# A change to a kernel

A Trainium2 kernel in raw Bass. Each change is traced through the code before it is run; then its result is given, and at the end why.

## The inputs

From the reference program:

~~~python
D_MODEL = 1024
BATCH = 1
SEQ = 512
DEPTH = 1
NSA_HEADS = 8
NSA_KV_GROUPS = 2
NSA_HPG = NSA_HEADS // NSA_KV_GROUPS
NSA_HEAD_DIM = 64
CMP_BLOCK = 32
CMP_STRIDE = 16
CMP_HIDDEN = 256
SLC_BLOCK = 64
SLC_COUNT = 16
WINDOW = 512
Q_BLOCK = 128
ROPE_THETA = 500000.0
ROPE_DIM = NSA_HEAD_DIM // 4
RET_HEADS = 4
RET_HEAD_DIM = 128
RET_CHUNK = 128
RET_ROT_BASE = 10000.0
MLP_HIDDEN = 4 * D_MODEL
NORM_EPS = 1e-6
NEG = -1e30
BIG = 1e30
NSA_Q_W = NSA_HEADS * NSA_HEAD_DIM
NSA_KV_W = NSA_KV_GROUPS * NSA_HEAD_DIM
RET_W = RET_HEADS * RET_HEAD_DIM
IN_SIZES = (NSA_Q_W, NSA_KV_W, NSA_KV_W, NSA_KV_W, NSA_KV_W, NSA_KV_W, NSA_KV_W, 3 * NSA_HEADS,
            RET_W, RET_W, RET_W, RET_W, D_MODEL, D_MODEL)
IN_WIDTH = sum(IN_SIZES)
CHUNK = 64
HEAD_DIM = 64
FOX_HEADS = 8
DSA_HEADS = 8
IDX_HEADS = 8
IDX_DIM = 32
TOPK_MAX = 256
ROPE_FRACTION = 4
D_FF = 2816
N_SUBLAYERS = 3
FOX_WIDTH = FOX_HEADS * HEAD_DIM
DSA_WIDTH = DSA_HEADS * HEAD_DIM
D_IN = sum(IN_SIZES_2)
def setup_inputs(seed=0):
    out = dict(first_inputs(seed))
    for name, value in second_inputs(seed + 1).items():
        if name != "x":
            out[name + "_2"] = value
    return out
def setup_inputs(seed=0):
    import zlib
    import numpy as np
    out = dict(_drawn_inputs(seed))
    spreads = {}
    factors = {'norm_mix': 3.777,
     'cmp_pos_k': 8.0,
     'cmp_pos_v': 3.876,
     'norm_mlp': 3.072,
     'norm_final': 2.802,
     'ada_b_2': 3.493,
     'norm_g_2': 4.241,
     'fox_f_bias_2': 64.0,
     'fox_qk_g_2': 8.0,
     'dsa_qk_g_2': 8.0}
    for name, (base, spread) in spreads.items():
        noise = np.random.default_rng([zlib.crc32(name.encode()), seed]).standard_normal(out[name].shape)
        drawn = base * np.exp(spread * noise) if base else spread * noise
        out[name] = jnp.asarray(drawn.astype(out[name].dtype))
    for name, factor in factors.items():
        out[name] = (out[name] * factor).astype(out[name].dtype)
    return out
~~~

## The kernel

This version passes the check below. Parts that the changes do not touch are left out, as marked.

~~~python
import math
from contextlib import ExitStack
import numpy as np
import concourse.bass as bass
from concourse import mybir
F32 = mybir.dt.float32
F32R = mybir.dt.float32r
I32 = mybir.dt.int32
ALU = mybir.AluOpType
ACT = mybir.ActivationFunctionType
AX = mybir.AxisListType.X
P = 128
S = 512
NT = S // P
# ... lines 15 to 17 left out
SLOTS = 4
# ... lines 19 to 24 left out
W1 = dict(q=0, kc=512, vc=640, ks=768, vs=896, kw=1024, vw=1152, gates=1280, rq=1304, rk=1816, rv=2328, rg=2840,
          ga=3352, gb=4376)
W2 = dict(fq=0, fk=512, fv=1024, ff=1536, dq=1544, dk=2056, dv=2120, iq=2184, ik=2440, iw=2472, ga=2480, gb=3504)
MLP_H = 4096
# ... lines 29 to 40 stand in the diff
    at, n = {}, 0
    for name, count in (("nsa", 10), ("rq", 4), ("cmpk", 4), ("rk", 4), ("cmpv", 4), ("rvg", 8), ("mixb1", 12), ("mixa1", 12), ("out1", 8),
                        ("up0", 16), ("down0", 16), ("up1", 16), ("down1", 16),
                        ("f1up0", 24), ("f1down0", 12), ("f1up1", 20), ("f1down1", 10),
                        ("fox", 8), ("dsa", 11), ("mixa2", 12), ("mixb2", 12), ("out2", 8),
                        ("f2up0", 24), ("f2down0", 12), ("f2up1", 20), ("f2down1", 10)):
        at[name] = n
        n += count
    return at, n
AT, N_SLABS = weight_stream()
def proj_blocks():
    rope = lambda t, i, trig, perm, scale=1.0: ("rope", t, i, trig, perm, scale)
    nsa = [("B", W1["q"] + 128 * b, 256, True, [rope("qT", 2 * b + c, 0, C_PN, 0.125) for c in range(2)]) for b in range(2)]
# ... lines 54 to 56 left out
    rq = [("B", W1["rq"] + 256 * b, 128, False, [rope("rqT", 2 * b + c, 1, C_PR) for c in range(2)]) for b in range(2)]
    rk = [("B", W1["rk"] + 256 * b, 128, False,
# ... lines 59 to 64 left out
    dsa = [("K", W2["dk"], 0, False, [("normrope", "dkT", 0, 3, 0, C_PN), rope("ikT", 0, 1, C_PI)])]
# ... lines 66 to 68 left out
    dsa += [("A", W2["fv"] + 256 * b, 128, ("fv", 256 * b)) for b in range(2)]
    return nsa, rq, rk, rvg, fox, dsa
def plan_projection(blocks):
    chunks, per_block = [], []
    for n, b in enumerate(blocks):
        mine = []
        if b[0] in "BK":
            for c in b[4]:
                if c[0] in ("rope", "norm", "normrope"):
                    mine.append(len(chunks))
                    chunks.append(c)
        per_block.append(mine)
# ... lines 81 to 90 stand in the diff
    with ExitStack() as ctx:
        def sem(name):
            return ctx.enter_context(nc.semaphore(name))
        base = 16512
        used = [base]
        def sb(name, shape, dt=F32, at=None):
            size = int(np.prod(shape[1:])) * 4
            if at is None:
                at = used[0]
                used[0] += (size + 31) // 32 * 32
                assert used[0] <= 229344, used[0]
            return nc.alloc_sbuf_tensor_at(name, list(shape), dt, offset=at)
# ... lines 103 to 115 left out
        rqT, rkT, qT, srg, kvT, rv = (t4(n, a) for n, a in (("rqT", 0), ("rkT", 8), ("qT", 16), ("srg", 24),
# ... lines 117 to 152 left out
        trig = sb("trig", [P, 2, 2, S])
        cst = sb("cst", [P, C_END])
# ... lines 155 to 159 left out
        st = sb("st", [P, 4, S])
        tmp = sb("tmp", [P, 4, S])
        rstd = sb("rstd", [P, S])
        gtil, gsq, gfin = sb("gtil", [P, 8]), sb("gsq", [P, 8]), sb("gfin", [P, 8])
        early, root = sb("early", [P, 8]), sb("root", [P, 6, NT])
        hidrow = rstd[:, :].rearrange("p (v n) -> p v n", v=2)
        narrowT = rstd
        Pb = sb("Pb", [P, 2, S])
        posi = sb("posi", [P, S], I32, used[0])
        PT = sb("PT", [P, 2, S])
        SQ = [Pb[:, 0, :], Pb[:, 1, :], PT[:, 0, :], PT[:, 1, :]]
# ... lines 171 to 189 left out
        BUF = dict(rqT=rqT, rkT=rkT, qT=qT, srg=srg, kvT=kvT, rv=rv, vrow=vrow, fqT=fqT, fkT=fkT, dqT=dqT, fv=fv,
                   iqT=iqT, ikT=ikT, dkT=dkT)
        ps = ctx.enter_context(nc.psum_tensor("ps", [P, 8, S], F32))
        col = lambda c, n=1: cst[:, c:c + n]
# ... lines 194 to 198 left out
        w_landed = [sem(f"w_landed{i}") for i in range(SLOTS)]
        w_hi = sem("w_hi")
        w_split = sem("w_split")
        w_used = sem("w_used")
        ld_x = [sem(f"ld_x{t}") for t in range(NT)]
        ld_rest, ld_misc = sem("ld_rest"), sem("ld_misc")
        x_summed = sem("x_summed")
        ld_cst, ld_rows, ld_pos, ld_dmat, ld_w2 =  (sem(n) for n in ("ld_cst", "ld_rows", "ld_pos",
                                                                          "ld_dmat", "ld_w2"))
        ld_wsm = sem("ld_wsm")
        wsm_hi, wsm_ready = sem("wsm_hi"), sem("wsm_ready")
        x_turned, x_ready = sem("x_turned"), sem("x_ready")
        vec_turned, vec_ready, vec_scaled = sem("vec_turned"), sem("vec_ready"), sem("vec_scaled")
        cond_sig, cond_ready = sem("cond_sig"), sem("cond_ready")
        ada_landed = [sem(f"ada_landed{i}") for i in range(ADA_SLOTS)]
        mod_added, mod_turned, mod_summed = (sem(n) for n in ("mod_added", "mod_turned", "mod_summed"))
        trig_arg, trig_ready = sem("trig_arg"), sem("trig_ready")
        n_add, n_rcp, n_all = sem("n_add"), sem("n_rcp"), sem("n_all")
        lt_sq, lt_add, lt_sum, lt_root, lt_rcp, lt_all = (sem(n) for n in ("lt_sq", "lt_add", "lt_sum", "lt_root", "lt_rcp", "lt_all"))
        gf_sq, root_ready, dn_scaled = sem("gf_sq"), sem("root_ready"), sem("dn_scaled")
        n_sq, n_sum, n_root, n_t, n_hi, h_ready = (sem(n) for n in ("n_sq", "n_sum", "n_root", "n_t", "n_hi", "h_ready"))
        dve = sem("dve_chain")
# ... lines 221 to 226 stand in the diff
            sem(n) for n in ("cm_shift", "cm_blk", "cm_sig", "cm_hid", "cm_turn", "cm_hidT", "cm_out", "cm_done"))
        f_z, f_e, f_l, f_scan, f_copied, f_hi, f_ready = (sem(n) for n in ("f_z", "f_e", "f_l", "f_scan",
                                                                            "f_copied", "f_hi", "f_ready"))
        ix_mm, ix_relu, ix_acc = sem("ix_mm"), sem("ix_relu"), sem("ix_acc")
        mx_ready, ix_sel = sem("mx_ready"), sem("ix_sel")
        dn_done = sem("dn_done")
        up_mm, up_relu, up_t, up_hi, up_ready = (sem(n) for n in ("up_mm", "up_relu", "up_t", "up_hi", "up_ready"))
        ff_g, ff_u, ff_sig, ff_m1, ff_m2, ff_hi, ff_ready = (sem(n) for n in ("ff_g", "ff_u", "ff_sig", "ff_m1", "ff_m2",
                                                                              "ff_hi", "ff_ready"))
        y_turned, y_ready, y_stored = sem("y_turned"), sem("y_ready"), sem("y_stored")
        BL = dict(zip(("nsa", "rq", "rk", "rvg", "fox", "dsa"), proj_blocks()))
        PLAN = {name: plan_projection(b) for name, b in BL.items()}
        G0, P0, R0, SL0 = {}, {}, {}, {}
        g = p = r = sl = 0
        n_out = {"A": 4, "G": 2, "B": 2, "K": 6}
        for name, blocks in BL.items():
# ... lines 243 to 249 left out
        post_event, last_event = {}, {}
# ... lines 251 to 259 left out
        for name in BL:
            for v in range(len(PLAN[name][0])):
                SLOT_FREE[name, v] = slot_event.get(v % 4, -1) + 1
# ... lines 263 to 265 left out
        for name in BL:
            for turn in PLAN[name][1]:
                for kind, v in turn:
                    if kind == "ms":
# ... lines 270 to 275 stand in the diff
        for name, blocks in BL.items():
            g, s = G0[name], AT[name]
            for b in blocks:
                s += {"A": 2, "B": 2, "K": 1, "G": 0}[b[0]]
                for x in range(n_out[b[0]]):
                    if b[0] != "G" and x == {"A": 3, "B": 1, "K": 3}[b[0]]:
# ... lines 282 to 293 left out
        SHIFT = {3: mod[:, 0:8], 4: mod[:, 24:32], 5: mod[:, 48:56]}
# ... lines 295 to 311 left out
        SELECTED = [0, 0, 4, 12, 20, 27, 34, 40, 46, 57, 68, 78, 88, 96, 102, 102, 102, 102, 102]
        at_qk, at_max, at_exp, at_nrm, at_tr, at_pt, at_pv, at_hi, at_done = (
            {ph: sem(f"{ph}_{w}") for ph in ("nsa", "fd")} for w in ("qk", "max", "exp", "nrm", "tr", "pt", "pv", "hi", "done"))
# ... lines 315 to 332 left out
        def _(sp):
            def load(s, src, after=None):
                slot = AT_SLOT(s)
# ... lines 336 to 340 left out
                if len(src.shape) == 4:
                    for g in range(2):
                        dst = raw[:, slot, :].rearrange("p (k g n) -> p k g n", k=src.shape[1], g=2)[:, :, g, :]
                        sp.dma_start(dst, src[:, :, g, :]).then_inc(w_landed[slot], 16)
                    return
                for a in (0, 64):
                    dst = raw[a:a + 64, slot, :]
                    if len(src.shape) == 3:
                        dst = dst.rearrange("p (k n) -> p k n", k=src.shape[1])
# ... lines 350 to 370 left out
            def load_rows(name, w, k0):
                s0 = AT[name]
                K = DOWN_K[name]
# ... lines 374 to 450 left out
        def _(pool):
            def low(s, i=None):
                slot = s % SLOTS
# ... lines 454 to 483 left out
        def _(pe):
# ... lines 485 to 497 left out
            def norm(n):
# ... lines 499 to 515 left out
            def idle(n, count):
# ... lines 517 to 519 left out
                hi, _ = slab(s, 8)
# ... lines 521 to 527 left out
            def spread(n, bank):
                for t in range(NT):
                    mm = pe.matmul(ps[:, bank, t * P:t * P + P], root[:, n, t:t + 1].broadcast_to([P, P]), ident,
# ... lines 531 to 534 left out
                token_sums(LATE[e][7], 6, True, True).then_inc(lt_sum, 1)
            def late_spread(e):
                pe.wait_ge(lt_rcp, e + 1)
                spread(1 + e, 7).then_inc(lt_all, 1)
# ... lines 539 to 550 stand in the diff
                for n in range(len(blocks) + 2):
                    if n < len(blocks):
                        b = blocks[n]
                        if b[0] == "B":
# ... lines 555 to 590 left out
                        elif b[0] == "G":
# ... lines 592 to 597 left out
                            pe.wait_ge(pj_ev, g + 1)
# ... lines 599 to 604 left out
                        else:
# ... lines 606 to 618 left out
                            pe.wait_ge(pj_ev, g)
                            for rowsrc in (dkrow, ikrow):
                                bk = bank(g)
                                for t in range(NT):
                                    mm = pe.transpose(ps[:, bk, t * P:t * P + P], rowsrc[:, t, :], ident)
                                mm.then_inc(pj_mm, 1)
# ... lines 625 to 647 stand in the diff
            def retention():
                def pv(x):
                    h, j = x // NT, x % NT
# ... lines 651 to 653 left out
                    pe.matmul(ps[:, 3 + h % 2, j * P:S], rv[:, j, h * P:h * P + P], tmp[:, x % 4, 0:S - j * P],
                              start=j == 0, stop=j == NT - 1).then_inc(rt_pv, 1)
                pe.wait_ge(pj_dve, PEND["rvg"])
                pe.wait_ge(pj_ev, GEND["rvg"])
# ... lines 658 to 666 left out
                    if x % NT == 2 and 6 <= x:
                        head_sum(x // NT - 1)
            def compress_hidden(kv):
# ... lines 670 to 675 stand in the diff
                    hi, lo = slab(s)
                    for k in range(4):
                        kk = 4 * q + k
# ... lines 679 to 681 left out
            def compress_out():
                pe.wait_ge(cm_hid, 2)
                pe.wait_ge(ld_w2, 32)
                pe.wait_ge(pj_dve, PEND["rvg"])
                for kv in range(2):
                    for hc in range(2):
                        at = (2 * kv + hc) * 64
# ... lines 689 to 743 left out
            def nsa_attention():
# ... lines 745 to 754 left out
                def turn(u, j):
# ... lines 756 to 842 left out
            def fd_attention():
                def score_pair(u, p):
                    kind, i, cc = UNITS2[u]
# ... lines 846 to 863 left out
                def turn(u, j):
# ... lines 865 to 874 left out
                def values(u, j):
                    kind, i, cc = UNITS2[u]
# ... lines 877 to 959 left out
            def up(h):
                s0, u0 = AT[f"up{h}"], 16 * h
                def blocks(i, first=False, before=()):
                    for b in range(2):
                        for q in range(2):
# ... lines 965 to 969 left out
                            for x in range(8):
                                opening = first and h == 0 and b == 0
                                c, k = (x % 2, x // 2) if opening else (x // 4, x % 4)
                                ch, kk = 2 * b + c, 4 * q + k
# ... lines 974 to 986 left out
                turn = lambda b: lambda: turn_modulation(b)
                turns = ({2: {1: turn(0)}, 3: {0: lambda: late_sum(0), 3: lambda: (turn_modulation(1), late_spread(0))}},
# ... lines 989 to 991 left out
            def ffn_up(f, h, hn):
# ... lines 993 to 995 left out
                def blocks(i, first=False, before=()):
# ... lines 997 to 1020 left out
                if f == 0 and h == 0:
                    turn = lambda b: lambda: turn_modulation(b)
                    turns = {0: {3: turn(5)}, 1: {3: turn(6)}, 3: {0: lambda: late_sum(1), 3: turn(7)},
# ... lines 1024 to 1097 left out
        def _(sc):
            def high(s, i=None, per=SLOTS):
                if i is None and s >= N_SLABS:
                    return
                slot = s % SLOTS
# ... lines 1103 to 1122 left out
            def norm(n, late=()):
# ... lines 1124 to 1159 left out
                for m in range(KD):
# ... lines 1161 to 1163 left out
                    if n in SHIFT:
                        sc.activation(hhi[:, m, :], st[:, 2 + m % 2, :], ACT.Identity,
                                      bias=SHIFT[n][:, m:m + 1]).then_inc(n_hi, 1)
                    else:
                        sc.activation(hhi[:, m, :], st[:, 2 + m % 2, :], ACT.Copy).then_inc(n_hi, 1)
            def plain_highs(n, late):
                for m in range(KD):
                    sc.wait_ge(x_ready, X_BEFORE_NORM[n] + m + 1)
                    sc.activation(hhi[:, m, :], xT[:, m, :], ACT.Identity, scale=GAIN[n][:, m:m + 1]).then_inc(n_hi, 1)
                for s in late:
                    high(s)
# ... lines 1175 to 1184 stand in the diff
                        hooks[n]()
                    if n < len(BL[name]):
                        b = BL[name][n]
                        if b[0] == "K":
                            sc.wait_ge(pj_ev, GEND["fox"])
                            sc.activation(ikrow.rearrange("p t (a d) -> p t a d", a=4),
                                          rowS[:, :, 8:40].unsqueeze(2).broadcast_to([P, NT, 4, 32]), ACT.Copy)
                            for t in range(NT):
                                sc.wait_ge(*OUT_DONE[g])
                                sc.activation(dvrow[:, t, :], ps[:, g % 4, 64:128], ACT.Copy)
                                sc.activation(dkrow[:, t, :].rearrange("p (a d) -> p a d", a=2),
                                              ps[:, g % 4, 0:64].unsqueeze(1).broadcast_to([P, 2, 64]), ACT.Copy)\
                                  .then_inc(pj_ev, 1)
                                g += 1
                        for c in (b[4] if b[0] in "BK" else ()):
                            sc.wait_ge(*OUT_DONE[g])
                            o = ps[:, g % 4, :]
                            if c[0] == "copy":
                                sc.activation(BUF[c[1]][:, c[2], :], o, ACT.Copy).then_inc(pj_ev, 1)
# ... lines 1204 to 1209 stand in the diff
                            else:
                                if SLOT_FREE[name, v]:
                                    sc.wait_ge(pj_dve, SLOT_FREE[name, v])
                                scale = c[5] if c[0] == "rope" else 1.0
                                a = sc.activation(st[:, v % 4, :], o, ACT.Copy, scale=scale)
                                if c[0] != "rope":
                                    if msq >= 4:
                                        sc.wait_ge(pj_dve, MS_EVENT[msq - 4] + 1)
# ... lines 1218 to 1223 stand in the diff
                            for t in range(NT):
                                sc.wait_ge(*OUT_DONE[g])
                                sc.activation(BUF[b[3][0]][:, t, b[3][1]:b[3][1] + 256], ps[:, g % 4, 0:256], ACT.Copy)\
                                  .then_inc(pj_ev, 1)
                                g += 1
                        if b[0] == "G":
                            w = b[1]
                            sc.wait_ge(*OUT_DONE[g])
                            sc.activation(narrowT[0:w, :], ps[0:w, g % 4, :], ACT.Copy).then_inc(pj_ev, 1)
                            sc.wait_ge(*OUT_DONE[g + 1])
                            rows_of = ps[:, (g + 1) % 4, 0:NT * w].rearrange("p (t n) -> p t n", t=NT)
                            if b[2] == "gates":
                                sc.activation(gates[:, :, :], rows_of, ACT.Sigmoid).then_inc(pj_ev, 1)
# ... lines 1237 to 1248 stand in the diff
                            s += 1
            def retention_high(h):
                sc.wait_ge(rt_o, h + 1)
                sc.activation(O1["b"][0][:, h, :], rkT[:, h, :], ACT.Copy).then_inc(rt_hi, 1)
            def retention():
                for h in range(4):
                    sc.wait_ge(rt_pv, 4 * h + 4)
                    sc.activation(rkT[:, h, :], ps[:, 3 + h % 2, :], ACT.Copy)
                    sc.activation(SQ[h], ps[:, 3 + h % 2, :], ACT.Square).then_inc(rt_ev, 1)
                    sc.wait_ge(rt_sum, h + 1)
                    sc.activation(SQ[h], ps[:, 3 + h % 2, :], ACT.Sqrt, bias=col(C_EPS)).then_inc(rt_root, 1)
            def shift_dmas(kv):
# ... lines 1261 to 1264 left out
            def nsa_attention():
                def exponentials(u, p):
                    for g in range(2):
                        h = 2 * p + g
                        x = 4 * u + h
                        sc.wait_ge(at_max["nsa"], x + 1)
                        if u >= 3 and h == 0:
                            sc.wait_ge(at_tr["nsa"], TURNS1[u - 2])
                        sc.activation(P3[u % 3][:, h, 0:WIDTH1[u]], ps[:, x % 3, 0:WIDTH1[u]], ACT.Exp, scale=-1.0,
                                      bias=nmax[:, u % 4, h:h + 1], accum_out=ssum[:, u % 4, h:h + 1]).then_inc(at_exp["nsa"], 1)
                def copy_turned(u, j):
                    t, nk = TURNS1[u] + j, min(P, WIDTH1[u])
                    sc.wait_ge(at_tr["nsa"], t + 1)
                    if t >= 4:
                        sc.wait_ge(at_pv["nsa"], t - 3)
                    else:
                        sc.wait_ge(rt_m, t + 1)
                    sc.activation(SQ[t % 4][0:nk, :], ps[0:nk, 3 + t % 2, :], ACT.Copy).then_inc(at_pt["nsa"], 1)
# ... lines 1283 to 1324 left out
            def fd_attention():
                def exponentials(u, p):
                    n = BLOCKS2[u] * P
                    for g in range(2):
# ... lines 1329 to 1333 left out
                        sc.activation(P3[u % 3][:, h, 0:n], ps[:, x % 3, 0:n], ACT.Exp, scale=-1.0,
                                      bias=nmax[:, u % 4, h:h + 1], accum_out=ssum[:, u % 4, h:h + 1]).then_inc(at_exp["fd"], 1)
# ... lines 1336 to 1421 left out
            def ffn_up(f, h):
                u0 = 22 * f + 12 * h
                def chunks(i, units=(0, 0)):
                    at = lambda c, k: i * 2 + (u0 + c + k)
# ... lines 1426 to 1466 left out
            with nc.allow_non_contiguous_dma(reason="9 narrow columns"):
                sc.dma_start(cst[:, C_MISC:C_END], T["consts"][:, C_MISC:C_END]).then_inc(ld_misc, 16)
            vectors = [(V_MIX, T["norm_mix"][0]), (V_MLP, T["norm_mlp"][0]), (V_FINAL, T["norm_final"]),
                       (V_G2, T["norm_g_2"][0].rearrange("s d -> (s d)")), (V_C, T["c_2"][0]), (V_ADAB, T["ada_b_2"][0])]
            for at, v in vectors:
                n = v.shape[0] // P
                sc.dma_start(rows[at:at + n, 0:P], v.rearrange("(r p) -> r p", p=P)).then_inc(ld_rows, 16)
            for at, v in ((V2_PEK, T["cmp_pos_k"][0]), (V2_PEV, T["cmp_pos_v"][0])):
                sc.dma_start(rows[at:at + CMP_S, P:2 * P], v.rearrange("(s l) d -> s (l d)", l=2)).then_inc(ld_rows, 16)
            for at, v in ((V2_FQ, T["fox_qk_g_2"][0]), (V2_DQ, T["dsa_qk_g_2"][0])):
                for half in range(2):
                    sc.dma_start(rows[at:at + 2, P + 64 * half:P + 64 * half + 64], v).then_inc(ld_rows, 16)
            sc.dma_start(foxb[:, :], T["fox_f_bias_2"][0].rearrange("(h a) -> h a", a=1)).then_inc(ld_rows, 16)
            sc.dma_start(posi[:, :], T["positions"].broadcast_to([P, S])).then_inc(ld_pos, 16)
            sc.dma_start(cst[:, C_HD128:C_MISC], T["consts"][:, C_HD128:C_MISC]).then_inc(ld_rest, 16)
# ... lines 1482 to 1494 left out
                        sc.wait_ge(mod_added, u - ADA_SLOTS + 1)
                    sc.dma_start(ada_slot(u), ada[k * P:(k + 1) * P, b * D:(b + 1) * D])\
                      .then_inc(ada_landed[u % ADA_SLOTS], 16)
# ... lines 1498 to 1504 stand in the diff
                    high(AT[name] + SLOTS + q)
                sc.wait_ge(w_used, AT[name] + 4)
                sc.activation(hidrow[0:62, kv, :], ps[0:62, 0, 0:256], ACT.Sigmoid).then_inc(cm_sig, 1)
            projection("nsa", {2: lambda: [sines((tb, 0)) for tb in range(2)]})
            sc.wait_ge(pj_dve, PEND["nsa"])
            sc.wait_ge(pj_ev, GEND["nsa"])
            shift_dmas(0)
            projection("rq")
# ... lines 1513 to 1523 left out
            sc.wait_ge(pj_ev, GEND["nsa"])
# ... lines 1525 to 1561 left out
        def _(v_):
            ve = v_
            chain = [0]
            def link(ins):
                chain[0] += 1
                ins.then_inc(dve, 1)
                ve.wait_ge(dve, chain[0])
# ... lines 1569 to 1572 left out
            def norm(n):
# ... lines 1574 to 1600 left out
            def add_squares(n, m):
# ... lines 1602 to 1605 left out
                ve.tensor_tensor(SQUARES[m], SQUARES[m - 1], SQUARES[m], ALU.add).then_inc(n_add, 1)
# ... lines 1607 to 1610 left out
            def late_add(e, m):
# ... lines 1612 to 1614 left out
                ve.tensor_tensor(LATE[e][m], LATE[e][m - 1], LATE[e][m], ALU.add).then_inc(lt_add, 1)
            def late_root(e):
# ... lines 1617 to 1621 left out
                ve.reciprocal(root[:, 1 + e, :], root[:, 1 + e, :]).then_inc(lt_rcp, 1)
# ... lines 1623 to 1627 left out
            def trig_tables(b):
                ve.wait_ge(ld_pos, 16 * (b + 1))
                ve.wait_ge(ld_misc, 16)
# ... lines 1631 to 1636 stand in the diff
                for tb in range(2):
                    link(ve.tensor_scalar(ang, posf, col(C_INV + 2 * b + tb), None, ALU.mult))
                    for f in range(2):
                        r = trig[:, tb, f, :]
                        link(ve.tensor_scalar(k, ang, 1 / (2 * math.pi), 0.25 if f == 0 else 0.0, ALU.mult, ALU.add))
                        link(ve.tensor_scalar(k, k, MAGIC, MAGIC, ALU.add, ALU.subtract))
                        link(ve.scalar_tensor_tensor(out=r, in0=k, scalar=-c1, in1=ang, op0=ALU.mult, op1=ALU.add))
                        link(ve.scalar_tensor_tensor(out=r, in0=k, scalar=-c2, in1=r, op0=ALU.mult, op1=ALU.add))
                        link(ve.scalar_tensor_tensor(out=r, in0=k, scalar=-c3, in1=r, op0=ALU.mult, op1=ALU.add))
                        link(ve.tensor_scalar(r, r, math.pi / 2 if f == 0 else 0.0, 3.1415925, ALU.add, ALU.min))
                        ve.tensor_scalar(r, r, -3.1415925, None, ALU.max).then_inc(trig_arg, 1)
            def projection(name, table_base, hooks={}):
# ... lines 1649 to 1668 stand in the diff
                            r = SQ[root % 4]
                            ve.wait_ge(pj_root, root + 1)
                            link(ve.reciprocal(r, r))
                            dst = BUF[c[1]][:, c[2], :] if c[0] == "norm" else st[:, v % 4, :]
                            gc = QKG[c[3]]
                            ve.scalar_tensor_tensor(out=dst, in0=st[:, v % 4, :], scalar=vec2[:, gc:gc + 1], in1=r,
# ... lines 1675 to 1692 stand in the diff
                x = 0
                for h in range(4):
                    for j in range(NT):
# ... lines 1696 to 1699 left out
                        ve.tensor_tensor(tmp[:, x % 4, 0:n], ps[:, x % 3, 0:n], dmat[:, h, 0:n], ALU.mult).then_inc(rt_sd, 1)
                        x += 1
                retention_root(0)
            def retention_root(h):
                ve.wait_ge(rt_root, h + 1)
                ve.reciprocal(SQ[h], SQ[h]).then_inc(rt_rcp, 1)
            def compress_blocks(kv):
                ve.wait_ge(cm_shift, 64 * (kv + 1))
# ... lines 1708 to 1719 left out
            def compress_hidden(kv):
                ve.wait_ge(cm_sig, kv + 1)
                ve.tensor_tensor(hidrow[0:62, kv, :], ps[0:62, 0, 0:256], hidrow[0:62, kv, :], ALU.mult).then_inc(cm_hid, 1)
# ... lines 1723 to 1801 left out
            def fd_attention():
                def maxima(u, p):
                    for g in range(2):
# ... lines 1805 to 1808 left out
                        kind, i, cc = UNITS2[u]
# ... lines 1810 to 1839 left out
                for r in range(n + 2):
                    if r >= 4 and r % 2 == 0:
                        outputs(r // 2 - 2)
                    half = (SELECTED[r] + SELECTED[r + 1]) // 2
# ... lines 1844 to 1880 left out
            def index_sums(u):
# ... lines 1882 to 1885 left out
                for a, h in enumerate(heads):
# ... lines 1887 to 1889 left out
                    else:
                        ve.wait_ge(ix_acc, SUMS[u] + a)
                        ins = ve.scalar_tensor_tensor(out=w, in0=r, scalar=iw, in1=w, op0=ALU.mult, op1=ALU.add)
# ... lines 1893 to 1926 left out
            def modulation(start, end):
                for u in range(start, end):
# ... lines 1929 to 1935 left out
                    else:
                        ve.wait_ge(mod_added, u)
                        ins = ve.scalar_tensor_tensor(out=total, in0=w, scalar=c, in1=total, op0=ALU.mult, op1=ALU.add)
# ... lines 1939 to 1957 left out
            def up(h):
                counts, unit = ((MOD_UP0, 0), (MOD_UP1, 32))[h]
                sums = ({8: 0, 15: 1}, {2: 2, 6: 3, 15: 4})[h]
                for n in range(16):
                    c, at = n % 4, 16 * h + n + 1
# ... lines 1963 to 1979 left out
            def ffn_up(f, h):
                u0 = 22 * f + 12 * h
                def chunks(i, first=False):
                    at = lambda c: i * 2 + (u0 + c + 1)
# ... lines 1984 to 2074 left out
            norm(5)
            ffn(1, mod[:, 64:72])
def constants():
    c = np.zeros((P, C_END), np.float32)
    r = np.arange(P)
    c[:, C_ID:C_ID + P] = np.eye(P)
# ... lines 2081 to 2094 stand in the diff
        t = i * P + r
        end = 16 * np.arange(N_CMP) + 31
        c[:, C_CMP + 32 * i:C_CMP + 32 * i + N_CMP] = np.where(end[None, :] <= t[:, None], 0.0, NEG)
        c[:, C_AV + i] = t >= 31
    f32 = np.float32
    def inverse(base, rot):
        return np.exp(f32(-math.log(base)) * np.arange(rot // 2, dtype=f32) * f32(2.0) / f32(rot))
    def inverse2(rot):
        return (500000.0 ** (-np.arange(0, rot, 2, dtype=f32) / f32(rot)).astype(np.float64)).astype(f32)
    for n, (inv, width) in enumerate(((inverse(500000.0, 16), 64), (inverse(10000.0, 128), 128), (inverse2(16), 64),
                                      (inverse2(8), 32))):
        half = len(inv)
# ... lines 2107 to 2134 left out
~~~

## The check

Each version is built for the chip and then run in the instruction-level simulator with its race detector on. The run must end, and the outputs must be finite and agree with the reference within bounds. A version can fail by a data race, a semaphore race, a deadlock, NaN or inf, wrong values, a read of memory that it has not written, or a refusal by the build. The simulator fills memory that was never written with NaN and refuses most reads of bytes that still belong to an earlier tile. The race detector takes semaphore waits and drains, with what follows from them, as order. Queue order serves between TensorE's matmuls and transposes, except in the row-tile case below; on another engine it does not order a compute instruction's write after an earlier compute instruction's read, whatever the distance. It also counts as data races, when nothing orders them, two engines on one PSUM bank and 32-partition quadrant, reads included; two matmuls from different row tiles of one tiling mode into one bank and quadrant; and two Pool instructions in which different Q7 cores both read or both write the same 16 partitions, the cores being counted from each operand's start partition. A wait on an engine's compute instruction covers its earlier compute instructions. Most reads of SBUF or PSUM bytes last written under another tensor's name are refused, padding included.

## Change 1, to the kernel above

~~~diff
--- before.py
+++ after.py
@@ -29,12 +29,15 @@
 FFN_H = 2816
 N_CMP = (S - 32) // 16 + 1
 CMP_S = 16
-C_ID, C_MEAN, C_HD128, C_HD64, C_PN, C_PR, C_PI, C_CAUSAL, C_ADM, C_CMP, C_MISC = [i * P for i in range(11)]
+C_ID, C_MEAN, C_HD128, C_HD64, C_CAUSAL, C_ADM, C_CMP, C_MISC = [i * P for i in range(8)]
 C_AV = C_MISC
 C_INV = C_MISC + NT
 C_EPS = C_INV + 4
 C_EPS2 = C_EPS + 1
-C_END = C_EPS2 + 1
+C_SIGN = C_EPS2 + 1
+C_END = C_SIGN + 3
+C_PN, C_PR, C_PI = range(3)
+ROTATED = {C_PN: (64, 16), C_PR: (128, 128), C_PI: (32, 8)}
 V_MIX, V_MLP, V_FINAL, V_G2, V_C, V_ADAB = 0, 8, 16, 24, 48, 56
 V2_PEK, V2_PEV, V2_FQ, V2_FK, V2_DQ, V2_DK, V2_N = 0, 16, 32, 33, 34, 35, 36
 def weight_stream():
@@ -81,10 +84,10 @@
     turns = []
     for n in range(len(blocks) + 2):
         now = []
+        if 0 <= n - 1 < len(blocks):
+            now += [("perm" if chunks[v][0] == "rope" else "ms", v) for v in per_block[n - 1]]
         if 0 <= n - 2 < len(blocks):
             now += [("perm", v) for v in per_block[n - 2] if chunks[v][0] == "normrope"]
-        if 0 <= n - 1 < len(blocks):
-            now += [("perm" if chunks[v][0] == "rope" else "ms", v) for v in per_block[n - 1]]
         turns.append(now)
     return chunks, turns
 def mix_kernel(nc, T, out):
@@ -221,6 +224,8 @@
         act = sem("act_chain")
         pj_mm, pj_ev, pj_post, pj_root, pj_dve, pj_silu = (sem(n) for n in ("pj_mm", "pj_ev", "pj_post", "pj_root",
                                                                              "pj_dve", "pj_silu"))
+        rot_clear, pj_cos = sem("rot_clear"), sem("pj_cos")
+        rot_landed = [sem(f"rot_landed{i}") for i in range(6)]
         rt_qk, rt_sd, rt_pv, rt_ev, rt_sum, rt_root, rt_rcp, rt_m, rt_o, rt_hi, rt_done = (
             sem(n) for n in ("rt_qk", "rt_sd", "rt_pv", "rt_ev", "rt_sum", "rt_root", "rt_rcp", "rt_m", "rt_o", "rt_hi", "rt_done"))
         cm_shift, cm_blk, cm_sig, cm_hid, cm_turn, cm_hidT, cm_out, cm_done = (
@@ -270,6 +275,36 @@
                         n_ms[name, v] = len(MS_EVENT)
                         MS_EVENT[len(MS_EVENT)] = post_event[name, kind, v]
         post_ms = lambda name, v: n_ms[name, v]
+        ROT_SLOT, ROT_LANDED, ROT_FREE = {}, {}, {}
+        landed, taken, ropes = {}, {}, {}
+        for name in BL:
+            ring = [SQ[0], SQ[1], SQ[2], SQ[3]] if name in ("nsa", "rq", "rk") else [tmp[:, 0, :], tmp[:, 1, :]]
+            kind_of = "sq" if len(ring) == 4 else "tmp"
+            for turn in PLAN[name][1]:
+                for kind, v in turn:
+                    if kind == "perm":
+                        c = PLAN[name][0][v]
+                        slot = ropes.get(kind_of, 0) % len(ring)
+                        ropes[kind_of] = ropes.get(kind_of, 0) + 1
+                        at = slot if kind_of == "sq" else 4 + slot
+                        width, rot = ROTATED[c[4] if c[0] == "rope" else c[5]]
+                        landed[at] = landed.get(at, 0) + 16 * 2 * (P // width)
+                        ROT_SLOT[name, v] = (at, ring[slot])
+                        ROT_LANDED[name, v] = landed[at]
+                        ROT_FREE[name, v] = taken.get(at, 0)
+                        taken[at] = post_event[name, "perm", v] + 1
+        COS, COS_OF, COS_END = {}, {}, {}
+        n_cos = 0
+        for name, blocks in BL.items():
+            g, v = G0[name], 0
+            for b in blocks:
+                for c, ch in enumerate(b[4] if b[0] in "BK" else ()):
+                    if ch[0] == "rope":
+                        n_cos += 1
+                        COS[g + n_out[b[0]] - len(b[4]) + c] = COS_OF[name, v] = n_cos
+                    v += ch[0] in ("rope", "norm", "normrope")
+                g += n_out[b[0]]
+            COS_END[name] = n_cos
         N_ROW_DMAS = 13
         OUT_DONE = {}
         mm = 0
@@ -539,12 +574,13 @@
             def projection(name, hn):
                 chunks, turns = PLAN[name]
                 s, g = AT[name], G0[name]
-                p, v = P0[name], 0
                 out_of = []
                 blocks = BL[name]
                 def bank(x):
                     if x >= 4:
                         pe.wait_ge(pj_ev, x - 3)
+                    if x - 4 in COS:
+                        pe.wait_ge(pj_cos, COS[x - 4])
                     if name in after_compress and x < G0[name] + 4 and x % 4 == 0:
                         pe.wait_ge(cm_hid, after_compress[name])
                     return x % 4
@@ -625,23 +661,13 @@
                                 out_of.append(g)
                                 g += 1
                     for kind, v in turns[n]:
-                        c = chunks[v]
-                        if p >= 4:
-                            pe.wait_ge(pj_dve, p - 3)
                         if kind == "ms":
                             pe.wait_ge(pj_ev, out_of[v] + 1)
                             m = post_ms(name, v)
-                            pe.matmul(ps[:, 4 + p % 4, :], cst[:, C_HD64:C_HD64 + P], SQ[m % 4], start=True, stop=True)\
+                            if m >= 4:
+                                pe.wait_ge(pj_root, m - 3)
+                            pe.matmul(ps[:, 4 + m % 4, :], cst[:, C_HD64:C_HD64 + P], SQ[m % 4], start=True, stop=True)\
                               .then_inc(pj_post, 1)
-                        else:
-                            if c[0] == "rope":
-                                pe.wait_ge(pj_ev, out_of[v] + 1)
-                            else:
-                                pe.wait_ge(pj_dve, post_event[name, "ms", v] + 1)
-                            perm = c[4] if c[0] == "rope" else c[5]
-                            pe.matmul(ps[:, 4 + p % 4, :], cst[:, perm:perm + P], st[:, v % 4, :], start=True, stop=True)\
-                              .then_inc(pj_post, 1)
-                        p += 1
             def head_sum(h):
                 pe.wait_ge(rt_ev, h + 1)
                 pe.matmul(ps[:, 3 + h % 2, :], cst[:, C_HD128:C_HD128 + P], SQ[h], start=True, stop=True).then_inc(rt_sum, 1)
@@ -670,6 +696,7 @@
                 name = ("cmpk", "cmpv")[kv]
                 pe.wait_ge(cm_blk, kv + 1)
                 pe.wait_ge(pj_ev, GEND[("rq", "rk")[kv]])
+                pe.wait_ge(pj_cos, COS_END[("rq", "rk")[kv]])
                 for q in range(4):
                     s = AT[name] + q
                     pe.wait_ge(w_split, s + 1)
@@ -1175,10 +1202,21 @@
             def late_squares(e, m0, m1):
                 for m in range(m0, m1):
                     sc.activation(LATE[e][m], xT[:, m, :], ACT.Square).then_inc(lt_sq, 1)
+            def fetch_halves(name, v, kind):
+                width, rot = ROTATED[kind]
+                at, dst = ROT_SLOT[name, v]
+                sc.wait_ge(rot_clear, 1)
+                if ROT_FREE[name, v]:
+                    sc.wait_ge(pj_dve, ROT_FREE[name, v])
+                for h in range(P // width):
+                    for a, b in ((0, rot // 2), (rot // 2, 0)):
+                        r0 = h * width
+                        sc.dma_start(dst[r0 + a:r0 + a + rot // 2], st[r0 + b:r0 + b + rot // 2, v % 4, :])\
+                          .then_inc(rot_landed[at], 16)
             def projection(name, hooks={}):
                 chunks, turns = PLAN[name]
                 s = AT[name]
-                g, v, x, root, silu, p = G0[name], 0, 0, R0[name], SL0[name], P0[name]
+                g, v, root, silu, copied = G0[name], 0, R0[name], SL0[name], {}
                 msq = R0[name]
                 for n in range(len(BL[name]) + 2):
                     if n in hooks:
@@ -1204,6 +1242,8 @@
                             elif c[0] == "silu":
                                 if silu - 2 >= SL0[name]:
                                     sc.wait_ge(pj_silu, silu - 1)
+                                elif silu == SL0[name]:
+                                    sc.wait_ge(pj_dve, P0[name])
                                 sc.activation(Pb[:, silu % 2, :], o, ACT.Copy)
                                 sc.activation(PT[:, silu % 2, :], o, ACT.Sigmoid).then_inc(pj_ev, 1)
                                 silu += 1
@@ -1218,6 +1258,10 @@
                                     a = sc.activation(SQ[msq % 4], o, ACT.Square)
                                     msq += 1
                                 a.then_inc(pj_ev, 1)
+                                copied[v] = g
+                                if c[0] == "rope" and name != "dsa":
+                                    sc.wait_ge(pj_ev, g + 1)
+                                    fetch_halves(name, v, c[4])
                                 v += 1
                             g += 1
                         if b[0] == "A":
@@ -1237,12 +1281,18 @@
                             else:
                                 sc.activation(rowS[:, :, :], rows_of, ACT.Copy).then_inc(pj_ev, 1)
                             g += 2
-                    for kind, _ in turns[n]:
+                    for kind, u in turns[n]:
                         if kind == "ms":
-                            sc.wait_ge(pj_post, p + 1)
-                            sc.activation(SQ[root % 4], ps[:, 4 + p % 4, :], ACT.Sqrt, bias=col(C_EPS)).then_inc(pj_root, 1)
+                            m = post_ms(name, u)
+                            sc.wait_ge(pj_post, m + 1)
+                            sc.activation(SQ[root % 4], ps[:, 4 + m % 4, :], ACT.Sqrt, bias=col(C_EPS)).then_inc(pj_root, 1)
                             root += 1
-                        p += 1
+                        elif chunks[u][0] == "normrope":
+                            sc.wait_ge(pj_dve, post_event[name, "ms", u] + 1)
+                            fetch_halves(name, u, chunks[u][5])
+                        elif name == "dsa":
+                            sc.wait_ge(pj_ev, copied[u] + 1)
+                            fetch_halves(name, u, chunks[u][4])
                     if n < len(BL[name]):
                         for _ in range({"A": 2, "B": 2, "K": 1, "G": 0}[BL[name][n][0]]):
                             high(s + SLOTS)
@@ -1498,7 +1548,9 @@
             def sines(table):
                 for f in range(2):
                     sc.wait_ge(trig_arg, 4 * table[1] + 2 * table[0] + f + 1)
-                    sc.activation(trig[:, table[0], f, :], trig[:, table[0], f, :], ACT.Sin).then_inc(trig_ready, 1)
+                    kind = C_PN if table[0] == 0 else (C_PR, C_PI)[table[1]]
+                    sc.activation(trig[:, table[0], f, :], trig[:, table[0], f, :], ACT.Sin,
+                                  scale=col(C_SIGN + kind) if f else 1.0).then_inc(trig_ready, 1)
             def compress_sigmoids(kv):
                 name = ("cmpk", "cmpv")[kv]
                 for q in range(4):
@@ -1631,6 +1683,9 @@
                 if b == 1:
                     ve.wait_ge(ff_ready, 12)
                 link(ve.tensor_copy(posf, posi[:, :]))
+                if b == 0:
+                    ve.memset(Pb[:, :, :], 0.0)
+                    ve.memset(PT[:, :, :], 0.0).then_inc(rot_clear, 1)
                 c1, c2 = 6.28125, 1.934051513671875e-03
                 c3 = 2 * math.pi - c1 - c2
                 ang, k = tmp[:, 0, :], tmp[:, 1, :]
@@ -1649,20 +1704,19 @@
                 chunks, turns = PLAN[name]
                 p, root, silu = P0[name], R0[name], SL0[name]
                 g = G0[name]
-                first_perm = [True]
+                def rotate(v):
+                    c = chunks[v]
+                    at, r = ROT_SLOT[name, v]
+                    tb = c[3] if c[0] == "rope" else c[4]
+                    dst = BUF[c[1]][:, c[2], :]
+                    if c[0] == "normrope":
+                        link(ve.tensor_tensor(dst, st[:, v % 4, :], trig[:, tb, 0, :], ALU.mult))
+                    ve.wait_ge(rot_landed[at], ROT_LANDED[name, v])
+                    link(ve.tensor_tensor(r, r, trig[:, tb, 1, :], ALU.mult))
+                    ve.tensor_tensor(dst, dst, r, ALU.add).then_inc(pj_dve, 1)
                 for n in range(len(BL[name]) + 2):
                     if n in hooks:
                         hooks[n]()
-                    if n < len(BL[name]):
-                        b = BL[name][n]
-                        if b[0] == "B":
-                            for c in range(2):
-                                if b[4][c][0] == "silu":
-                                    ve.wait_ge(pj_ev, g + c + 1)
-                                    ve.tensor_tensor(srg[:, b[4][c][2], :], Pb[:, silu % 2, :], PT[:, silu % 2, :],
-                                                     ALU.mult).then_inc(pj_silu, 1)
-                                    silu += 1
-                        g += n_out[b[0]]
                     for kind, v in turns[n]:
                         c = chunks[v]
                         if kind == "ms":
@@ -1675,18 +1729,28 @@
                                                     op0=ALU.mult, op1=ALU.mult).then_inc(pj_dve, 1)
                             root += 1
                         else:
-                            if first_perm[0]:
+                            if c[0] == "normrope":
+                                ve.wait_ge(pj_dve, post_event[name, "ms", v] + 1)
+                            else:
+                                ve.wait_ge(pj_cos, COS_OF[name, v])
+                            rotate(v)
+                        p += 1
+                    if n < len(BL[name]):
+                        b = BL[name][n]
+                        for c, ch in enumerate(b[4] if b[0] in "BK" else ()):
+                            x = g + n_out[b[0]] - len(b[4]) + c
+                            if ch[0] == "silu":
+                                ve.wait_ge(pj_ev, x + 1)
+                                ve.tensor_tensor(srg[:, ch[2], :], Pb[:, silu % 2, :], PT[:, silu % 2, :],
+                                                 ALU.mult).then_inc(pj_silu, 1)
+                                silu += 1
+                            elif ch[0] == "rope":
                                 ve.wait_ge(trig_ready, table_base + 4)
-                                first_perm[0] = False
-                            tb = c[3] if c[0] == "rope" else c[4]
-                            ve.wait_ge(pj_post, p + 1)
-                            if p >= 1:
-                                ve.wait_ge(pj_dve, p)
-                            link(ve.tensor_tensor(tmp[:, 0, :], st[:, v % 4, :], trig[:, tb, 0, :], ALU.mult))
-                            link(ve.tensor_tensor(tmp[:, 1, :], ps[:, 4 + p % 4, :], trig[:, tb, 1, :], ALU.mult))
-                            ve.tensor_tensor(BUF[c[1]][:, c[2], :], tmp[:, 0, :], tmp[:, 1, :], ALU.add)\
-                              .then_inc(pj_dve, 1)
-                        p += 1
+                                ve.wait_ge(pj_ev, x + 1)
+                                ve.scalar_tensor_tensor(out=BUF[ch[1]][:, ch[2], :], in0=ps[:, x % 4, :],
+                                                        scalar=ch[5], in1=trig[:, ch[3], 0, :],
+                                                        op0=ALU.mult, op1=ALU.mult).then_inc(pj_cos, 1)
+                        g += n_out[b[0]]
             def retention():
                 ve.wait_ge(pj_silu, 4)
                 ve.wait_ge(ld_dmat, 16)
@@ -2081,14 +2145,8 @@
     c[:, C_MEAN:C_MEAN + P] = 1.0 / D
     c[:, C_HD128:C_HD128 + P] = 1.0 / 128
     c[:, C_HD64:C_HD64 + P] = (r[:, None] // 64 == r[None, :] // 64) / 64.0
-    for at, width, rot in ((C_PN, 64, 16), (C_PR, 128, 128), (C_PI, 32, 8)):
-        half = rot // 2
-        for m in range(P):
-            d = m % width
-            if d < half:
-                c[m + half, at + m] = -1.0
-            elif d < rot:
-                c[m - half, at + m] = 1.0
+    for kind, (width, rot) in ROTATED.items():
+        c[:, C_SIGN + kind] = np.where(r % width < rot // 2, -1.0, 1.0)
     c[:, C_CAUSAL:C_CAUSAL + P] = np.where(r[None, :] <= r[:, None], 0.0, NEG)
     c[:, C_ADM:C_ADM + P] = np.where(r[None, :] // 64 <= r[:, None] // 64, 0.0, NEG)
     for i in range(NT):
~~~

### Trace

1. Hunks in order.
- Constants: the three permutation matrices leave `cst`. `C_SIGN` takes 3 columns, and `C_PN, C_PR, C_PI` become 0, 1, 2.
- `plan_projection`: the block n-1 items now come before the `normrope` perms of block n-2.
- New semaphores `rot_clear`, `pj_cos`, `rot_landed[0..5]`, and tables `ROT_SLOT`, `ROT_LANDED`, `ROT_FREE`, `COS`, `COS_OF`, `COS_END`.
- PE: `bank` also waits on `pj_cos`, the perm matmuls go, and mean squares use bank `4 + m % 4` behind `pj_root`.
- `compress_hidden` adds a `pj_cos` wait.
- ScalarE: `fetch_halves` copies half rows of `st` into SQ or `tmp` by DMA. It is called at evacuation, or in `turns[n]` for `normrope` and for dsa. Silu adds a wait.
- `sines`: the sign goes into the scale operand.
- VectorE: Pb and PT are cleared, `rotate` is new, and turns run before the block's cosine and silu work.
- `constants()`: sign columns.

2. Sign and scale. The old matrix gave row m the value -x[m+half] for d < half, and +x[m-half] up to rot. The new pair loop copies st[r0+half..] to dst[r0..] and st[r0..] to dst[r0+half..]. The sign is -1 where `r % width < rot // 2`. Sine is odd, so scaling its argument by -1 gives the same product. A [P,1] scale is a legal ACTIVATE operand. For kind C_PN the 8 + 8 rows of each 64 match ROTATED (64, 16). Closed.

3. Uncopied rows of the rotation slot. Are they initialised? For nsa, rq and rk the ring is SQ, cleared by the two memsets. `rot_clear` sits on the second memset, and a wait on it covers the first. `posi` shares PT's address, but `link(ve.tensor_copy(posf, posi[:, :]))` waits for that read before the clears. The placement of `posf` is left out. For dsa the ring is `tmp[:, 0/1, :]`, which `ang` and `k` wrote in full with finite values. Nothing printed leaves NaN there.

4. nsa by hand. Each B block has two ropes, v = 2n + c.
- Block 0: ScalarE writes st 0 and st 1 with `pj_ev`, waits `g + 1`, then issues 4 DMAs per chunk (P // 64 = 2 heads, 2 halves), worth 64 on `rot_landed[0]` and then on `[1]`.
- VectorE block 0 makes the cosine products. Turn 1 waits `pj_cos` and `rot_landed`, links the product, and adds.
- Block 2, v = 4: ScalarE waits for v = 0's perm event from turn 1. Its fetch was issued back at block 0.
- Bank reuse: x = 4 waits `pj_ev` 1 and `pj_cos` COS[0], so both readers of bank 0 are done.

The two engines both read that bank, though: ScalarE copies `o` and VectorE multiplies from `ps[:, x % 4, :]`. VectorE first waits `pj_ev, x + 1`, which ScalarE raises on its read's completion, so the reads are ordered. This stretch runs.

5. Rotation slot reuse. rq has P // 128 = 1, so 2 DMAs and 32 counts. A slot is rewritten only after `pj_dve` reaches `ROT_FREE`, the event of its previous rotate, which itself waited for the full landed total. No two users share an unfinished count. `compress_hidden` writes bank 0 after `COS_END`, so the cosine reader is finished. The first silu waits `pj_dve, P0["rvg"]` before writing Pb and PT, after all rk rotates. Closed.

6. fox. Only chunks on the `norm` path would appear as ms with no later perm. The ms of block n-1 runs in turn n on all engines. A slot reused at block n belongs to block n-2, whose ms was served by ScalarE in its turn n-1. PE's bank for m ≥ 4 waits for the Sqrt that read it. This ordering can progress.

7. dsa. Block 0 is K with v0 = `normrope` dkT and v1 = `rope` ikT. Lines 66 to 68 are left out, but the slab count helps: dsa has 11 slabs, K takes 1, the two fv A blocks take 4, and 6 remain, which is three B blocks. They carry dq (512 columns) and iq (256 columns), so v2,v3 are in block 1 and v4,v5 in block 2, unless a zero-slab G block stands between. The fox side already supplies `rowS` through `GEND["fox"]`, so nothing printed asks for one.

8. Turns for dsa with the new order. Block 0's items land in turn 1: ms v0, perm v1, as events 0 and 1. Turn 2 holds v2 and v3 (events 2, 3, either ms or perm), then perm v0 as event 4. Slot v4 % 4 = 0 was v0's, whose last use is event 4.

9. ScalarE at n = 2. The question is what it needs before evacuating v4. It runs `if SLOT_FREE[name, v]: sc.wait_ge(pj_dve, SLOT_FREE[name, v])`, with `slot_event.get(v % 4, -1) + 1`, that is P0 + 5. Only after all of block 2 is evacuated does it enter `for kind, u in turns[n]`, where for u = 0 it calls `fetch_halves(name, u, chunks[u][5])`.

10. VectorE for event 4. In `rotate(0)` it stops at `ve.wait_ge(rot_landed[at], ROT_LANDED[name, v])`. The only increments of that count for v0 come from the fetch in step 9, which stands behind the wait for event 4. Hence ScalarE waits on VectorE, and VectorE waits on a DMA that ScalarE has not issued.

11. Could events 2 and 3 already stop it? If v2 is a dq chunk, VectorE waits `pj_root` for a Sqrt that ScalarE does in turns[2], again behind the v4 wait. If it is an iq rope, its dsa fetch is also in turns[2]. Either block order stalls. Formerly PE produced the permuted half from its own queue, with perm v0 first in turn 2, so ScalarE could wait for it. Both the moved fetch and the reordered turn remove that way out.

12. Could the slot wait be looser than assumed? Lines 263 to 265, among them the one that fills `slot_event`, are left out. Guarding st 0 against v0's perm read is what the table must do. A smaller number would instead leave the overwrite of st 0 unordered with the fetch, a fault of another kind.

13. Weighing. The early phases nsa, rq, rk and rvg look ordered and numerically right. The cycle in dsa at turn 2 does not depend on timing: ScalarE before v4's evacuation, VectorE before the rotate of v0 or the Sqrt of v2. The remaining doubt is the hidden block list and `slot_event` lines. The forecast is a deadlock in the dsa projection.

Verdict before the run: it deadlocks (chance of passing: 5 in 100).

### Result

The version deadlocked.

~~~text
DeadlockException: Deadlock detected!
simulate(): machine quiescent with 13 timeline(s) still parked — deadlock:
  Core 0: ACT waits for DVE, DVE waits for ACT.
  The program has branches, so an instruction said to be still to come may never run.
  Core 0: ACT is stuck at I-12067 (Activation, kernel.py:1254): pj_dve (Sem160) is 25 and must be >= 28. DVE I-14751 (TensorScalarPtr, kernel.py:1728) would add 1, but comes 1 instruction after I-14749, where DVE is stuck; 10 more instructions would add to it.
  Core 0: DVE is stuck at I-14749 (Reciprocal, kernel.py:1725): pj_root (Sem159) is 9 and must be >= 10. ACT I-12076 (Activation, kernel.py:1288) would add 1, but comes 5 instructions after I-12067, wher
~~~

## Trying a fix

Steps 9 to 11 found this cycle: ACT's `SLOT_FREE` wait for v4 is the 28 against `pj_dve` 25, DVE's wait for v2's Sqrt is the 10 against `pj_root` 9. The repair fetches v0 before evacuation and puts its rotate first in the turn.

~~~diff
--- before.py
+++ after.py
@@ -85,8 +85,8 @@
     for n in range(len(blocks) + 2):
         now = []
+        if 0 <= n - 2 < len(blocks):
+            now += [("perm", v) for v in per_block[n - 2] if chunks[v][0] == "normrope"]
         if 0 <= n - 1 < len(blocks):
             now += [("perm" if chunks[v][0] == "rope" else "ms", v) for v in per_block[n - 1]]
-        if 0 <= n - 2 < len(blocks):
-            now += [("perm", v) for v in per_block[n - 2] if chunks[v][0] == "normrope"]
         turns.append(now)
     return chunks, turns
@@ -1222,4 +1222,8 @@
                     if n in hooks:
                         hooks[n]()
+                    for kind, u in turns[n]:
+                        if kind == "perm" and chunks[u][0] == "normrope":
+                            sc.wait_ge(pj_dve, post_event[name, "ms", u] + 1)
+                            fetch_halves(name, u, chunks[u][5])
                     if n < len(BL[name]):
                         b = BL[name][n]
@@ -1288,8 +1292,5 @@
                             sc.activation(SQ[root % 4], ps[:, 4 + m % 4, :], ACT.Sqrt, bias=col(C_EPS)).then_inc(pj_root, 1)
                             root += 1
-                        elif chunks[u][0] == "normrope":
-                            sc.wait_ge(pj_dve, post_event[name, "ms", u] + 1)
-                            fetch_halves(name, u, chunks[u][5])
-                        elif name == "dsa":
+                        elif name == "dsa" and chunks[u][0] == "rope":
                             sc.wait_ge(pj_ev, copied[u] + 1)
                             fetch_halves(name, u, chunks[u][4])
~~~

In dsa turn 2 ScalarE needs only v0's earlier `ms` event to issue the fetch, VectorE then rotates v0 without any Sqrt, and v4's slot comes free. The later `normrope` chunks follow the same order, and the event tables are built from the new turns. The two `tmp` slots are reused only after earlier rotates. Left-out hooks, or a later fault that the deadlock hid, remain the risk. Chance of passing: 75 in 100.

The patched version passed the check.

The pass confirms that dsa now runs to its end with values in bounds; the patched version was not run on a chip. The patch cures the cycle by moving the fetch with its waits and by restoring the turn order; it adds no new wait. It gives up the change's reordering of `plan_projection`, while the DMA rotation stays. By the code either half alone would still stall, but neither was run alone. No other printed place needs the same mend.

## Why change 1 failed

The rule comes from the code and the message: an engine must not wait for an increment that its own later instruction has to enable. Before the change v0's perm came first in turn 2 and its matmul stood in TensorE's queue, so the slot's release needed nothing that ScalarE issued after its wait. The Trainium skill's "PSUM — Partial Sum Buffer" calls the ScalarE and VectorE queues strict FIFO, so a chip would hang as well.

The trace in hindsight. Steps 8 to 11 decided it, and they hold. The message shows the stop that step 11 gave as its first alternative, v2 being a dq chunk; the missing fetch of step 10 lies later on VectorE. Steps 7, 9 and 12 leaned on left-out lines: the dsa block list, inferred from 11 slabs, and the filling of `slot_event`. The first result fits both readings, since 28 - 25 = 3 is P0+5 against P0+2, and a wait for a tenth root fits v2 as dq. Step 4's "Each B block has two ropes" was too general. On the same reading P0["dsa"] is 23; with eight norms in fox and four ropes in rq, 11 ropes remain for nsa and rk together, an odd number, so some B block there has only one. The deadlock does not turn on this.

To carry over. When a producing step moves from one engine's queue to another that also waits to reuse the source slot, place the step before that wait. Recount the slot's release event whenever the turn order changes, since every item put ahead of it joins the wait.
